# A change to a kernel

A Trainium2 kernel in raw Bass. Each change is traced through the code before it is run; then its result is given, and at the end why.

## The inputs

From the reference program:

~~~python
D_MODEL = 1024
BATCH = 1
SEQ = 2048
DEPTH = 1
DEC_BATCH = 8
DEC_SEQ = 8
PAST_LEN = 2048
PAGE_SIZE = 128
CONV_DIM = 1024
CONV_WIDTH = 3
N_HEADS = 8
N_KV_HEADS = 2
HEAD_DIM = 128
ATT_DIM = N_HEADS * HEAD_DIM
N_IDX_HEADS = 8
IDX_DIM = 64
TOPK_MAX = 256
Q_BLOCK = 128
EPS = 1e-6
NEG_INF = -1e30
kernel_name = "gated_conv_dsa_parallel_hybrid_step"
_drawn_inputs = setup_inputs
def setup_inputs(seed: int = 0) -> dict:
    key = jax.random.key(seed)
    ks = jax.random.split(key, 24)
    f32 = jnp.float32
    n_pages = PAST_LEN // PAGE_SIZE
    n_used = DEC_BATCH * n_pages
    n_phys = n_used + max(1, n_used // 4)
    p_cols = int(sum(_proj_sizes()))
    page_table = jax.random.permutation(ks[0], n_phys)[:n_used].reshape(DEC_BATCH, n_pages).astype(jnp.int32)
    nrm = lambda k, shape, s: jax.random.normal(k, shape, f32) * s
    return {
        "x_prompt": nrm(ks[1], (BATCH, SEQ, D_MODEL), 1.0),
        "x_sample": nrm(ks[2], (DEC_BATCH, DEC_SEQ, D_MODEL), 1.0),
        "c_prompt": nrm(ks[3], (BATCH, D_MODEL), 1.0),
        "c_sample": nrm(ks[4], (DEC_BATCH, D_MODEL), 1.0),
        "cache_k": nrm(ks[5], (DEPTH, n_phys, PAGE_SIZE, N_KV_HEADS, HEAD_DIM), 1.0),
        "cache_v": nrm(ks[6], (DEPTH, n_phys, PAGE_SIZE, N_KV_HEADS, HEAD_DIM), 1.0),
        "cache_kidx": nrm(ks[7], (DEPTH, n_phys, PAGE_SIZE, IDX_DIM), 1.0),
        "state_conv": nrm(ks[8], (DEPTH, DEC_BATCH, CONV_WIDTH - 1, CONV_DIM), 1.0),
        "page_table": page_table,
        "norm_g": 1.0 + nrm(ks[9], (DEPTH, D_MODEL), 0.05),
        "w_mod": nrm(ks[10], (DEPTH, D_MODEL, 3 * D_MODEL), 0.5 * D_MODEL ** -0.5),
        "b_mod": nrm(ks[11], (DEPTH, 3 * D_MODEL), 0.02),
        "w_in": nrm(ks[12], (DEPTH, D_MODEL, p_cols), D_MODEL ** -0.5),
        "conv_w": nrm(ks[13], (DEPTH, CONV_WIDTH, CONV_DIM), CONV_WIDTH ** -0.5),
        "q_norm": 1.0 + nrm(ks[14], (DEPTH, HEAD_DIM), 0.05),
        "k_norm": 1.0 + nrm(ks[15], (DEPTH, HEAD_DIM), 0.05),
        "w_proj_a": nrm(ks[16], (DEPTH, CONV_DIM, D_MODEL), CONV_DIM ** -0.5),
        "w_proj_b": nrm(ks[17], (DEPTH, ATT_DIM, D_MODEL), ATT_DIM ** -0.5),
        "w_out": nrm(ks[18], (DEPTH, D_MODEL, D_MODEL), D_MODEL ** -0.5),
    }
def setup_inputs(seed=0):
    import zlib
    import numpy as np
    out = dict(_drawn_inputs(seed))
    spreads = {}
    factors = {'cache_k': 6.474, 'cache_v': 5.188, 'cache_kidx': 5.534, 'q_norm': 8.0}
    for name, (base, spread) in spreads.items():
        noise = np.random.default_rng([zlib.crc32(name.encode()), seed]).standard_normal(out[name].shape)
        drawn = base * np.exp(spread * noise) if base else spread * noise
        out[name] = __import__('jax').numpy.asarray(drawn.astype(out[name].dtype))
    for name, factor in factors.items():
        out[name] = (out[name] * factor).astype(out[name].dtype)
    return out
~~~

## The kernel

This version passes the check below. Parts that the changes do not touch are left out, as marked.

~~~python
from contextlib import ExitStack
import numpy as np
import concourse.bass as bass
from concourse import mybir
F32, F32R = mybir.dt.float32, mybir.dt.float32r
BF16, F16 = mybir.dt.bfloat16, mybir.dt.float16
U32, I32 = mybir.dt.uint32, mybir.dt.int32
ALU = mybir.AluOpType
ACT = mybir.ActivationFunctionType
AX_X = mybir.AxisListType.X
P = 128
D = 1024
SEQ = 2048
# ... lines 14 to 19 left out
HEADS, KV, HD = 8, 2, 128
IH, ID = 8, 64
# ... lines 22 to 24 left out
TILE = 512
TILES = SEQ // TILE
BLOCKS = TILE // P
KC = D // P
# ... lines 29 to 34 stand in the diff
_at = 0
for _name, _size in SIZES:
    OFFSET[_name] = _at
# ... lines 38 to 44 stand in the diff
OUT_B = [("pb", f) for f in range(KC)]
OUT_Y = [("wo", f) for f in range(KC)]
GEMMS = [(t, n, f) for t in range(TILES) for n, f in PROJ_A + PROJ_B + OUT_B + OUT_Y]
NUMBER = {g: j for j, g in enumerate(GEMMS)}
def parts(t):
    return ("P", "S") if t == 0 else ("P",)
PRODUCTS = [(j, p) for j, (t, n, f) in enumerate(GEMMS) for p in parts(t)]
PBANK = {jp: i % 4 for i, jp in enumerate(PRODUCTS)}
# ... lines 53 to 55 left out
    def mark(self, *event):
        self.n += self.by
        self.values[event] = self.n
        return self.sem, self.by
# ... lines 60 to 62 left out
    def at(self, *event):
        return self.sem, self.values[event] if self.known else 1
    def end(self):
        return self.sem, max(self.values.values(), default=1)
def program(nc, ins, outs, plan):
    known = bool(plan)
    ctx = ExitStack()
    def signal(name, by=1):
        return Signal(ctx.enter_context(nc.semaphore(name)), plan.setdefault(name, {}), known, by)
    banks = plan.setdefault("banks", {})
    def bank(*key):
        return banks[key] if known else 4
# ... lines 75 to 77 left out
        at = cursor[0]
# ... lines 79 to 81 left out
    def at(name, shape, dt, offset):
        return nc.alloc_sbuf_tensor_at(name, shape, dt, offset=offset)
# ... lines 84 to 86 left out
    rKT, rV, rKH, rKL = region(16384), region(16384), region(8192), region(8192)
    rH, rW, rB, rM, rS = region(32768), region(24576), region(32768), region(16384), region(32768)
    KT = at("KT", [P, KV, SEQ], F32, rKT)
    V = at("V", [P, SEQ // P, KV * HD], F32, rV)
    KIH = at("KIH", [P, SEQ], F32R, rKH)
    KIL = at("KIL", [P, SEQ], F32R, rKL)
    HTH = at("HTH", [P, KC, TILE], F32R, rH)
    HTL = at("HTL", [P, KC, TILE], F32R, rH + 16384)
    LP = at("LP", [P, 2, 2, SEQ], F32, rH)
    BBH = at("BBH", [P, KC, TILE], F32R, rH)
# ... lines 97 to 102 stand in the diff
    RS = [at(f"RS{i}", [P, TILE], F32, rB + 2048 * (2 + i)) for i in range(2)]
    QO = [at(f"QO{i}", [P, TILE], F32, rB + 2048 * (4 + i)) for i in range(2)]
    KO = at("KO", [P, BLOCKS, P], F32, rB + 2048 * 6)
    KIO = at("KIO", [P, BLOCKS, ID], F32, rB + 2048 * 7)
    AS = at("AS", [P, 8, TILE], F32, rB + 16384)
    BAH = at("BAH", [P, KC, TILE], F32R, rB)
    BAL = at("BAL", [P, KC, TILE], F32R, rB + 16384)
# ... lines 110 to 116 left out
    MGH = at("MGH", [P, KC, TILE], F32R, rS)
    MGL = at("MGL", [P, KC, TILE], F32R, rS + 16384)
# ... lines 119 to 121 left out
    T = [at(f"T{i}", [P, TILE], F32, rT + 2048 * i) for i in range(5)]
# ... lines 123 to 129 left out
    ident = own("ident", [P, P])
# ... lines 131 to 142 left out
    LO, HI, MID, CNT, NEED, ABS = (small(24 + 6 * i, 5) for i in range(6))
# ... lines 144 to 146 left out
    RIN = small(84, 4).rearrange("p (u h) -> p u h", u=2)
    DUMMY = small(88, 1)
    GE = own("GE", [P, 5], U32)
# ... lines 150 to 160 stand in the diff
                       at("sKIH", [P, P], F32R, free_k[9] + 512), at("sKIL", [P, P], F32R, free_k[9] + 1024))
    sQI = at("sQI", [P, IH, NS], F32R, free_k[10])
    sWR = at("sWR", [P, NSEQ, IH, NNEW], F32, free_k[11])
    sV = at("sV", [NS, KV * HD], F32, rV + 4096)
# ... lines 165 to 169 left out
    sYT = [at(f"sYT{i}", [P, NS], F32, rV + 8832 + 256 * i) for i in range(2)]
    sKO = at("sKO", [NS, KV * HD], F32, rV + 9344)
    sKIO = at("sKIO", [NS, ID], F32, rV + 10368)
    sQT = at("sQT", [P, NS], F32, rV + 10624)
# ... lines 174 to 182 stand in the diff
    sST = at("sST", [P, RUN + 1, NS], F32, rS + 8192)
    sSC = at("sSC", [NS, PAST + NS], F32, rS + 8192 + 4352)
    sBX = at("sBX", [P, PAST + NS], F32, rS + 8192 + 4352 + 8448)
# ... lines 186 to 204 left out
    ps = [ctx.enter_context(nc.psum_tensor(f"ps{i}", [P, TILE], F32)) for i in range(8)]
# ... lines 206 to 209 left out
        signal(n) for n in ("biased", "conv_t", "conv_store", "constants_v", "xs_mod"))
    abs_values = plan.setdefault("abs_values", {})
    PAIRS = range(NSEQ // 2)
    PAGE_USES = [(what, 2 * u + e) for u in PAIRS for what in "kv" for e in range(2)]
# ... lines 214 to 226 left out
    ma_out = [signal(f"ma_out{i}", 16) for i in range(2)]
# ... lines 228 to 230 left out
    dve_step, pool_step, act_step = signal("dve_step"), signal("pool_step"), signal("act_step")
    silu_c, prep_t, prep_c = signal("silu_c"), signal("prep_t"), signal("prep_c")
    mod_mm, mod_ready = signal("mod_mm"), signal("mod_ready")
    sumsq, var, root_x, rstd, xnorm = (signal(n) for n in ("sumsq", "var", "root_x", "rstd", "xnorm"))
# ... lines 235 to 240 stand in the diff
    kx_t, kx_high, kx_split, s_idx, s_sum, s_score_t = (
# ... lines 242 to 249 stand in the diff
    gated, y_t, y_sum = signal("gated"), signal("y_t"), signal("y_sum")
    s_bx, s_bx_copy, s_kt, s_kt_copy, s_qk, s_logits, s_exp, s_pt, s_pt_copy, s_dg, s_pv, s_rb, s_attn, s_attn_z = (
        signal(n) for n in ("s_bx", "s_bx_copy", "s_kt", "s_kt_copy", "s_qk", "s_logits", "s_exp", "s_pt",
# ... lines 253 to 264 left out
        return src[0].rearrange("(k p) n -> p k n", p=P)[:, :, col:col + P]
    UNITS = [(b, pr) for b in range(BLOCKS) for pr in range(HEADS // 2)]
    PT_USES = [(t, u, c) for t in range(TILES) for u, (b, pr) in enumerate(UNITS) for c in range((BLOCKS * t + b + 2) // 2)]
# ... lines 268 to 273 stand in the diff
    s3 = lambda ap: ap.rearrange("p (s t) -> p s t", s=NSEQ)
    last_part = lambda t: parts(t)[-1]
    block = ctx.enter_context(nc.Block())
    @block.sync
    def _(sp):
        def load_w(j):
            if j >= len(GEMMS):
                return
            if j >= 3:
                sp.wait_ge(*product.at(j - 3, last_part(GEMMS[j - 3][0])))
# ... lines 284 to 289 left out
        def load_x(t):
            if t:
                sp.wait_ge(*attn_z.at(t - 1, UNITS[-1]))
            sp.dma_start(XN[:, :, :], ins["x_prompt"][0, t * TILE:(t + 1) * TILE].rearrange("(b p) d -> p b d", p=P)
                         ).then_inc(*x_in.mark(t, "P"))
            if t == 0:
                sp.dma_start(sXN[:, :], ins["x_sample"].rearrange("s t d -> (s t) d")).then_inc(*x_in.mark(t, "S"))
# ... lines 297 to 415 left out
    def _(act):
# ... lines 417 to 419 left out
        def split_high(j):
            if j < len(GEMMS):
                act.wait_ge(*w_in_[j % 3].at(j))
                act.activation(WH[j % 3][:, :, :], WR[j % 3][:, :, :], ACT.Copy).then_inc(*w_high.mark(j))
        act.wait_ge(*rows_in.at("all"))
        act.activation(C9[:, :], C9[:, :], ACT.Silu).then_inc(*silu_c.mark())
        def norm(t):
            act.wait_ge(*x_in.at(t, last_part(t)))
            for b in range(BLOCKS - 1):
                link(act.activation(JUNK[:, 0:D], XN[:, b, :], ACT.Square, accum_out=SS[:, b:b + 1]))
            b = BLOCKS - 1
            act.activation(JUNK[:, 0:D], XN[:, b, :], ACT.Square, accum_out=SS[:, b:b + 1]).then_inc(*sumsq.mark(t, "P"))
            if t == 0:
                act.wait_ge(*sumsq.at(t, "P"))
                act.activation(JUNK[0:NS, 0:D], sXN[:, :], ACT.Square, accum_out=NEED[0:NS, 0:1]).then_inc(*sumsq.mark(t, "S"))
            for p in parts(t):
                v, r, n = (SV, RT, P) if p == "P" else (NEED[:, 1:2], NEED[:, 2:3], NS)
                act.wait_ge(*var.at(t, p))
                act.activation(r[0:n], v[0:n], ACT.Sqrt).then_inc(*root_x.mark(t, p))
        def modulate(t):
            if t == 0:
                act.wait_ge(*mod_ready.at("AM"))
            for k in range(KC):
                act.wait_ge(*x_t.at(t, k))
                if k >= 2:
                    act.wait_ge(*h_ready.at(t, k - 2, "P"))
                elif t:
# ... lines 447 to 453 stand in the diff
                dst = (AS if p == "P" else sAS)[:, i % 8, :]
                act.wait_ge(*product.at(j, p))
                if i >= 8:
                    act.wait_ge(*a_done.at(t, i - 8, p))
# ... lines 458 to 461 left out
                if i in NORMED:
# ... lines 463 to 467 left out
                    act.activation(sq, src, ACT.Square).then_inc(*evac.mark(j, p))
                else:
                    act.activation(dst, src, ACT.Copy).then_inc(*evac.mark(j, p))
        def root_a(t, i):
# ... lines 472 to 474 left out
            for p in parts(t):
                act.wait_ge(*aux_done.at(t, i, p))
                if q >= 2:
                    act.wait_ge(*a_done.at(t, NORMED[q - 2], p))
                m = TILE if p == "P" else NS
                rs = (RS if p == "P" else sRS)[q % 2][:, :]
                act.activation(rs, ps[bank("aux", t, i, p)][:, 0:m], ACT.Sqrt, bias=EPSC, scale=1.0 / HD
# ... lines 482 to 487 stand in the diff
                        r = relus[0]
                        relus[0] += 1
# ... lines 490 to 494 left out
        def conv_taps(f):
            for p in parts(t):
                act.wait_ge(*u_ready.at(t, f, p))
                for w in (2, 1, 0):
                    if w == 0:
                        if f:
                            act.wait_ge(*ba_ready.at(t, f - 1, p))
# ... lines 502 to 507 left out
        def branch_high(f):
            for p in parts(t):
                act.wait_ge(*conv.at(t, f, p))
                if f == 0 and p == "P":
                    act.wait_ge(*q_out[0].at(t, HEADS - 2))
                    act.wait_ge(*q_out[1].at(t, HEADS - 1))
                    act.wait_ge(*k_out.at(t, 1))
                    act.wait_ge(*ki_out.at(t))
                    act.wait_ge(*a_done.at(t, len(PROJ_A) - 1, last_part(t)))
                if p == "P":
                    act.activation(BAH[:, f, :], T[0][:, :], ACT.Copy).then_inc(*ba_high.mark(t, f, p))
# ... lines 519 to 524 stand in the diff
                src = ps[PBANK[j, p]][:, 0:m]
                act.wait_ge(*product.at(j, p))
                tt = T if p == "P" else sT
                func = ACT.Copy
# ... lines 529 to 540 left out
                elif n == "ga":
                    if f >= 2:
                        act.wait_ge(*gate_mul.at(t, f - 2, p))
                    else:
                        act.wait_ge(*ba_ready.at(t, KC - 1, p))
                    dst, func = tt[1 + f % 2][:, :], ACT.Sigmoid
                elif n == "pa":
                    if f >= 2 and p == "P":
                        act.wait_ge(*ma_out[f % 2].at(t, f - 2))
# ... lines 550 to 595 left out
        def sample_attention():
            for u in PAIRS:
# ... lines 598 to 603 left out
                for m, (e, kv, c) in enumerate(KEY_GROUPS):
# ... lines 605 to 609 left out
                    act.activation(sKPT[:, c * TILE:(c + 1) * TILE], ps[5 + m % 2][:, :], ACT.Copy).then_inc(*s_kt_copy.mark(u, m))
# ... lines 611 to 620 left out
                act.activation(RB[0][:, 0:P], ps[7][:, P:2 * P], ACT.Copy).then_inc(*rb_copy.mark("S", u))
        def attend(t):
            for u in range(len(UNITS) + 1):
                if u < len(UNITS):
                    w = width(BLOCKS * t + UNITS[u][0])
                    for hh in range(2):
                        act.wait_ge(*row_max.at(t, u, hh))
# ... lines 628 to 630 left out
                        ins_.then_inc(*expd.mark(t, u, hh))
                if u >= 1:
                    v = u - 1
                    act.wait_ge(*rb.at(t, v))
# ... lines 635 to 640 stand in the diff
                act.wait_ge(*(attn_z.at(t, UNITS[-1]) if p == "P" else s_attn_z.at()))
            for k in range(KC):
                act.activation(BBH[:, k, :], BB[:, k, :], ACT.Copy).then_inc(*bb_high.mark(t, k, "P"))
# ... lines 644 to 649 stand in the diff
                act.wait_ge(*product.at(j, p))
                if n == "pb":
                    if f >= 2:
                        act.wait_ge(*mg_ready.at(t, f - 2, p))
                    act.activation((T if p == "P" else sT)[3 + f % 2][:, :], src, ACT.Copy).then_inc(*evac.mark(j, p))
                elif p == "P":
                    if f >= 2:
                        act.wait_ge(*y_t.at(t, f - 2, p))
                    act.activation(T[1 + f % 2][:, :], src, ACT.Copy, scale=MOD[:, 16 + f, 0:1]).then_inc(*evac.mark(j, p))
                else:
                    if f >= 2:
                        act.wait_ge(*y_t.at(t, f - 2, p))
                    act.activation(sYT[f % 2][:, :], src, ACT.Copy).then_inc(*evac.mark(j, p))
# ... lines 663 to 666 left out
        for t in range(TILES):
# ... lines 668 to 695 left out
                split_high(AFTER_PAGES[1])
            attend(t)
            attn_high(t)
# ... lines 699 to 707 stand in the diff
                evac_c(t, "wo", f, j)
                j += 1
            if t == 0:
                act.wait_ge(*conv_t.at("S"))
                for h in range(2):
                    ins_ = act.activation(sCO[:, h * TILE:(h + 1) * TILE], ps[bank("conv", "S", h)][0:2 * NSEQ, :], ACT.Copy)
                ins_.then_inc(*conv_store.mark("S"))
# ... lines 715 to 719 left out
    def _(pe):
        freed = {}
        count = [0]
        def claim(b):
            if b in freed:
                pe.wait_ge(*freed.pop(b))
        def aux(*key):
            b = 4 + count[0] % 4
            count[0] += 1
            banks[key] = b
            claim(b)
            return b
        def mm(out, lhsT, rhs, start=True, stop=True, **more):
            return pe.matmul(out, lhsT, rhs, start=start, stop=stop, **more)
# ... lines 734 to 755 left out
        freed[4] = prep_c.at("rows")
        freed[5] = prep_c.at("c")
        freed[6] = prep_c.at("state")
        freed[7] = mod_ready.at("AM")
        def turn_x(t):
            pe.wait_ge(*xnorm.at(t, last_part(t)))
# ... lines 762 to 767 left out
            if t == 0:
                b = aux("x_t", t, "S")
                for k in range(KC):
                    ins_ = turn(ps[b][:, k * NS:(k + 1) * NS], sXN[:, k * P:(k + 1) * P])
                ins_.then_inc(*x_t.mark(t, "S"))
                freed[b] = xs_mod.at()
# ... lines 774 to 803 stand in the diff
                m, blocks = (TILE, BLOCKS) if p == "P" else (NS, 1)
                src = (AS if p == "P" else sAS)[:, i % 8, :]
                rows = m // blocks
                pe.wait_ge(*evac.at(j, p))
                if i in NORMED:
                    b = aux("aux", t, i, p)
                    q = NORMED.index(i)
                    mm(ps[b][:, 0:m], ones[:, :], (SQ if p == "P" else sSQ)[q % 2][:, :]).then_inc(*aux_done.mark(t, i, p))
# ... lines 812 to 835 left out
        def turn_keys(t, i):
# ... lines 837 to 839 left out
            for p in parts(t):
# ... lines 841 to 846 left out
                ins_.then_inc(*aux_done.mark(t, "kT", f, p))
                freed[b] = a_done.at(t, i, p)
# ... lines 849 to 854 stand in the diff
                        mm(ps[b][:, 0:n], q, KIH[:, c:c + n], True, False)
                        mm(ps[b][:, 0:n], q, KIL[:, c:c + n], False, True).then_inc(*idx_done.mark(t, blk, h, c))
                        freed[b] = relu.at(relus[0])
                        relus[0] += 1
        relus = [0]
        def sample_index():
# ... lines 861 to 873 left out
            mm(ps[b][:, :], sKIL[:, :], sQI[:, :, :].rearrange("p h t -> p (h t)"), False, True).then_inc(*s_idx.mark("new"))
# ... lines 875 to 896 left out
        def sample_attention():
            for u in PAIRS:
# ... lines 899 to 956 left out
                mm(ps[7][:, P:2 * P], ones[:, :], DG[0][:, 0:P], skip_group_check=True).then_inc(*s_rb.mark(u))
                freed[7] = s_attn.at(u)
        ring = {"qk": 0, "tr": 0}
        def head_logits(t, u):
            blk, pr = UNITS[u]
            pe.wait_ge(*q_in[u % 2].at(t, u))
            for hh in range(2):
                for c, n in pieces(width(BLOCKS * t + blk)):
# ... lines 965 to 969 left out
                    ins_.then_inc(*qk.mark(t, u, hh, c))
                    freed[b] = logits.at(t, u, hh, c)
            qk.values[t, u] = qk.n
        def head_values(t, u):
# ... lines 974 to 976 left out
            def turn_p(c):
                b = 3 + ring["tr"] % 3
                ring["tr"] += 1
                banks["tr", t, u, c] = b
                claim(b)
                for kk in range(min(2, n - 2 * c)):
                    for hh in range(2):
# ... lines 984 to 990 stand in the diff
            turn_p(0)
# ... lines 992 to 998 stand in the diff
                    k = 2 * c + kk
                    ins_ = mm(ps[acc][:, 0:256], V[:, k, (pr // 2) * HD:(pr // 2 + 1) * HD],
                              T[p_slot(t, u, c)][:, kk * 256:(kk + 1) * 256], k == 0, k == n - 1)
                ins_.then_inc(*pv.mark(t, u, c))
            pv.values[t, u] = pv.n
            pe.wait_ge(*diag.at(t, u))
            mm(ps[acc][:, 256:512], ones[:, :], DG[u % 2][:, :]).then_inc(*rb.mark(t, u))
            freed[acc] = attn.at(t, u)
        def turn_y(t, f, j):
            for p in parts(t):
                b = aux("y", t, f, p)
                if p == "P":
                    pe.wait_ge(*evac.at(j, p))
# ... lines 1012 to 1020 left out
        freed[3] = mod_ready.at("gate")
# ... lines 1022 to 1064 left out
    def _(dve):
# ... lines 1066 to 1071 left out
        dve.wait_ge(*prep_t.at("state"))
        dve.tensor_copy(sHS[:, :, :, :].rearrange("p k s w -> p (k s w)"), ps[6][:, 0:128]).then_inc(*prep_c.mark("state"))
        dve.wait_ge(*prep_t.at("c"))
# ... lines 1075 to 1080 stand in the diff
                                   tokens.unsqueeze(2).to_broadcast([NS, 2, HEADS, NNEW]))
        ins_.then_inc(*constants_v.mark("sel"))
        dve.wait_ge(*piece.at())
# ... lines 1084 to 1089 left out
        def norm(t):
            for p in parts(t):
                if p == "P":
                    s, v, rt, r1, r2, n = SS, SV, RT, R1, R2, P
                else:
                    s, v, rt, r1, r2, n = NEED[:, 0:1], NEED[:, 1:2], NEED[:, 2:3], NEED[:, 3:4], NEED[:, 4:5], NS
                s, v, rt, r1, r2 = s[0:n], v[0:n], rt[0:n], r1[0:n], r2[0:n]
                dve.wait_ge(*sumsq.at(t, p))
                dve.tensor_scalar(v, s, 1.0 / D, EPS, ALU.mult, ALU.add).then_inc(*var.mark(t, p))
                dve.wait_ge(*root_x.at(t, p))
                link(dve.reciprocal(r1, rt))
                link(dve.tensor_tensor(r2, r1, r1, ALU.mult))
                link(dve.tensor_tensor(r2, r2, v, ALU.mult))
                link(dve.tensor_scalar(r2, r2, -0.5, 1.5, ALU.mult, ALU.add))
                link(dve.tensor_tensor(r1, r1, r2, ALU.mult))
                if p == "P":
                    for b in range(BLOCKS):
                        ins_ = dve.tensor_scalar(XN[:, b, :], XN[:, b, :], r1[:, b:b + 1], None, ALU.mult)
                else:
                    ins_ = dve.tensor_scalar(sXN[:, :], sXN[:, :], r1, None, ALU.mult)
                ins_.then_inc(*xnorm.mark(t, p))
# ... lines 1111 to 1117 left out
        def modulate(t):
            for k in range(KC):
                dve.wait_ge(*x_mod.at(t, k))
                if t and k == 0:
                    dve.wait_ge(*product.at(len(GEMMS) // TILES * t - KC - 1, last_part(t - 1)))
                dve.tensor_copy(HTH[:, k, :], T[3 + k % 2][:, :]).then_inc(*h_high.mark(t, k, "P"))
            if t == 0:
                dve.wait_ge(*x_t.at(t, "S"))
                v4 = lambda ap: ap.rearrange("p (k s t) -> p k s t", k=KC, s=NSEQ)
                tmp = v4(T[0][:, :])
                bc = lambda ap: ap[:, :, 1:9].unsqueeze(3).to_broadcast([P, KC, NSEQ, NNEW])
# ... lines 1129 to 1135 stand in the diff
                prompt = p == "P"
                m, blocks = (TILE, BLOCKS) if prompt else (NS, 1)
                rows = m // blocks
                src = (AS if prompt else sAS)[:, i % 8, :]
                if n == "ki":
                    dve.wait_ge(*evac.at(j, p))
                    hi, lo = (KIH, KIL) if prompt else (sKIH, sKIL)
                    cols = [slice(t * TILE, (t + 1) * TILE)] if prompt else [slice(0, NS), slice(NS, 2 * NS)]
                    if not prompt:
                        dve.tensor_copy(sW8[:, :], src[ID:ID + IH, :]).then_inc(*w8_ready.mark(t, p))
# ... lines 1146 to 1202 left out
                else:
                    dve.wait_ge(*evac.at(j, p))
                    hi = (T[1] if prompt else sT[1])[:, 0:m]
# ... lines 1206 to 1256 left out
        def select(t):
# ... lines 1258 to 1287 left out
            for row, n, c, name in rows:
                hi, lo, need = HI[0:n, c:c + 1], LO[0:n, c:c + 1], NEED[0:n, c:c + 1]
# ... lines 1290 to 1325 left out
        def mask_logits(t, u):
# ... lines 1327 to 1330 left out
            for hh in range(2):
                for x, (c, n) in enumerate(runs):
                    dve.wait_ge(*qk.at(t, u, hh, c))
                    ins_ = dve.tensor_tensor_reduce(LP[:, u % 2, hh, c:c + n], ps[bank("qk", t, u, hh, c)][:, 0:n],
                                                    scores(t)[:, blk, c:c + n], 1.0, -3e38, ALU.add, ALU.max,
                                                    PM[:, u % 2, hh, x:x + 1])
                    ins_.then_inc(*logits.mark(t, u, hh, c))
                dve.wait_ge(*logits.at(t, u, hh, runs[-1][0]))
                dve.tensor_reduce(NM[:, u % 2, hh:hh + 1], PM[:, u % 2, hh, 0:len(runs)], AX_X, ALU.max, negate=True
                                  ).then_inc(*row_max.mark(t, u, hh))
        def finish(t, u):
            blk, pr = UNITS[u]
            dve.wait_ge(*rb_copy.at(t, u))
            dve.tensor_tensor(BB[:, 2 * pr:2 * pr + 2, blk * P:(blk + 1) * P],
                              ps[6 + u % 2][:, 0:256].rearrange("p (h q) -> p h q", h=2),
                              RB[u % 2][:, :].rearrange("p (h q) -> p h q", h=2), ALU.mult).then_inc(*attn.mark(t, u))
        def attend(t):
            dve.wait_ge(*gate_mul.at(t, KC - 1, "P"))
            dve.wait_ge(*biased.at(t, index_blocks(t)[-1]))
            dve.wait_ge(*product.at(len(GEMMS) // TILES * t + len(PROJ_A) + len(PROJ_B) - 1, last_part(t)))
            mask_logits(t, 0)
            for u in range(len(UNITS)):
                if u + 1 < len(UNITS):
                    mask_logits(t, u + 1)
                dve.wait_ge(*expd.at(t, u, 1))
                link(dve.reciprocal(RIN[:, u % 2, :], SUM[:, u % 2, :]))
                if u >= 2:
                    dve.wait_ge(*rb.at(t, u - 2))
                for hh in range(2):
                    ins_ = dve.tensor_scalar(DG[u % 2][:, hh * P:(hh + 1) * P], ident[:, :], RIN[:, u % 2, hh:hh + 1], None, ALU.mult)
# ... lines 1361 to 1370 stand in the diff
                    finish(t, u - 1)
            finish(t, len(UNITS) - 1)
        def merge(t, f, j):
            for p in parts(t):
                x = (T if p == "P" else sT)[3 + f % 2][:, :]
                gate = (GB if p == "P" else sGB)[:, f, :]
                dve.wait_ge(*evac.at(j, p))
# ... lines 1378 to 1380 left out
                link(dve.tensor_tensor(x, x, T[1 + f % 2][:, :] if p == "P" else sMA[:, f, :], ALU.add))
                dve.tensor_copy((MGH if p == "P" else sMGH)[:, f, :], x).then_inc(*merged.mark(t, f, p))
# ... lines 1383 to 1396 left out
        def gate_sample(f, j):
            dve.wait_ge(*evac.at(j, "S"))
# ... lines 1399 to 1406 left out
        for t in range(TILES):
# ... lines 1408 to 1416 left out
                sample_attention()
            attend(t)
# ... lines 1419 to 1427 stand in the diff
                    gate_sample(f, j)
                if f:
# ... lines 1430 to 1433 left out
    def _(pool):
# ... lines 1435 to 1438 left out
        pool.affine_select(out=ident[:, :], in_=ident[:, :], compare_op=ALU.not_equal, fill=1.0, base=0,
                           pattern=[[-1, P]], channel_multiplier=1).then_inc(*constants.mark("ident"))
# ... lines 1441 to 1458 left out
        def gather_pages(n):
            what, s = PAGE_USES[n]
            if n < 3:
                pool.wait_ge(*product.at(AFTER_PAGES[0] - 1, "S"))
            else:
                before, q = PAGE_USES[n - 3]
                pool.wait_ge(*(s_kt.at(q // 2, 8 * (q % 2) + 7) if before == "k" else s_pv.at(q // 2, q % 2)))
            gather(sPG[n % 3][:, :, :].rearrange("p i d -> p (i d)"), ins["cache_" + what][0].rearrange("n p h d -> n p (h d)"),
                   s, pg_in[n % 3].mark(what, s))
        def h_low(t):
            for k in range(KC):
                pool.wait_ge(*h_high.at(t, k, "P"))
                pool.tensor_tensor(HTL[:, k, :], T[3 + k % 2][:, :], HTH[:, k, :].bitcast(F32), ALU.subtract
# ... lines 1472 to 1479 stand in the diff
                row = scores(t)[:, b, 0:width(i)]
                if b in index_blocks(t):
                    pool.wait_ge(dve_step.sem, abs_values[t, b] if known else 1)
                else:
                    link(pool.memset(row, 0.0))
                pool.affine_select(out=row[:, i * P:], in_=row[:, i * P:], compare_op=ALU.is_ge, fill=NEG, base=0,
                                   pattern=[[-1, P]], channel_multiplier=1).then_inc(*causal.mark(t, b))
            if t == 0:
                pool.wait_ge(dve_step.sem, abs_values[t, "S"] if known else 1)
                new = sSC[:, PAST:PAST + NS]
                v = new.rearrange("p (s t) -> p s t", s=NSEQ)
                link(pool.affine_select(out=new, in_=new, compare_op=ALU.is_ge, fill=NEG, base=0, pattern=[[-1, NS]],
                                        channel_multiplier=1))
                pool.affine_select(out=v, in_=v, compare_op=ALU.is_ge, fill=NEG, base=NNEW - 1, pattern=[[NNEW, NSEQ], [0, NNEW]],
                                   channel_multiplier=-1).then_inc(*causal.mark(t, "S"))
            causal.values[t,] = causal.n
        def conv_input(f, j):
            for p in parts(t):
                pool.wait_ge(*evac.at(j, p))
# ... lines 1499 to 1530 left out
                pool.tensor_tensor(x if p == "P" else sMA[:, f, :], x, g, ALU.mult).then_inc(*gate_mul.mark(t, f, p))
# ... lines 1532 to 1537 left out
        def attn_low(t):
            for k in range(KC):
                pool.wait_ge(*bb_high.at(t, k, "P"))
                pool.tensor_tensor(BBL[:, k, :], BB[:, k, :], BBH[:, k, :].bitcast(F32), ALU.subtract).then_inc(*bb_ready.mark(t, k, "P"))
                if t == 0:
                    pool.wait_ge(*bb_high.at(t, k, "S"))
                    pool.tensor_tensor(sBBL[:, k, :], sBB[:, k, :], sBBH[:, k, :].bitcast(F32), ALU.subtract
                                       ).then_inc(*bb_ready.mark(t, k, "S"))
        def merge_low(t, f):
            for p in parts(t):
                pool.wait_ge(*merged.at(t, f, p))
                x = (T if p == "P" else sT)[3 + f % 2][:, :]
                hi, lo = (MGH, MGL) if p == "P" else (sMGH, sMGL)
                pool.tensor_tensor(lo[:, f, :], x, hi[:, f, :].bitcast(F32), ALU.subtract).then_inc(*mg_ready.mark(t, f, p))
# ... lines 1552 to 1558 left out
        for t in range(TILES):
            j = len(GEMMS) // TILES * t
            for i in range(len(PROJ_A)):
                split_low(j + 2)
                j += 1
# ... lines 1564 to 1573 stand in the diff
                if n == "za":
                    convolve(f, j)
                if n == "uh" and f:
# ... lines 1577 to 1582 left out
            if t == 0:
# ... lines 1584 to 1588 left out
                pool.tensor_tensor(sBB[:, :, :], sBB[:, :, :], sSZB[:, :, :], ALU.mult).then_inc(*s_attn_z.mark())
# ... lines 1590 to 1622 left out
~~~

## The check

Each version is built for the chip and then run in the instruction-level simulator with its race detector on. The run must end, and the outputs must be finite and agree with the reference within bounds. A version can fail by a data race, a semaphore race, a deadlock, NaN or inf, wrong values, a read of memory that it has not written, or a refusal by the build. The simulator fills memory that was never written with NaN and refuses most reads of bytes that still belong to an earlier tile.

## Change 1, to the kernel above

~~~diff
--- before.py
+++ after.py
@@ -29,6 +29,7 @@
 NS = NSEQ * NNEW
 HALF = NS // 2
 STEPS = 28
+ACT_COPIES = 3
 SIZES = [("uh", 1024), ("ub", 1024), ("uc", 1024), ("za", 1024), ("q", 1024), ("k", 256), ("v", 256),
          ("qi", 512), ("ki", 64), ("wi", 8), ("zb", 1024), ("ga", 1024), ("gb", 1024)]
 OFFSET = {}
@@ -38,7 +39,7 @@
     _at += _size
 WIDTH = _at
 PROJ_A = [("ki", 0)] + [("k", h) for h in range(KV)] + [("v", h) for h in range(KV)] \
-    + [("qi", i) for i in range(IH // 2)] + [("q", h) for h in range(HEADS)]
+    + [("q", h) for h in range(HEADS)] + [("qi", i) for i in range(IH // 2)]
 PROJ_B = [(n, f) for f in range(KC) for n in ("uh", "uc", "ub", "za")] \
     + [(n, f) for f in range(KC) for n in ("ga", "pa")] \
     + [("zb", f) for f in range(KC)] + [("gb", f) for f in range(KC)]
@@ -97,6 +98,7 @@
     BBL = at("BBL", [P, KC, TILE], F32R, rH + 16384)
     WR = [at(f"WR{i}", [P, KC, P], F32, rW + 8192 * i) for i in range(3)]
     WL = [at(f"WL{i}", [P, KC, P], F32R, rW + 8192 * i) for i in range(3)]
+    WLH = [at(f"WLH{i}", [P, 2, KC, P], F32R, rW + 8192 * i) for i in range(3)]
     WH = [at(f"WH{i}", [P, KC, P], F32R, rW + 8192 * i + 4096) for i in range(3)]
     XN = at("XN", [P, BLOCKS, D], F32, rB)
     SQ = [at(f"SQ{i}", [P, TILE], F32, rB + 2048 * i) for i in range(2)]
@@ -150,11 +152,11 @@
     LT = own("LT", [P, 5], U32)
     free_k = [rKT + 2048, rKT + 4096, rKT + 6144, rKT + 10240, rKT + 12288, rKT + 14336,
               rKH + 2048, rKH + 4096, rKH + 6144, rKL + 2048, rKL + 4096, rKL + 6144]
-    sHTH, sHTL = at("sHTH", [P, KC, NS], F32R, free_k[0]), at("sHTL", [P, KC, NS], F32R, free_k[1])
-    sMGH, sMGL = at("sMGH", [P, KC, NS], F32R, free_k[0]), at("sMGL", [P, KC, NS], F32R, free_k[1])
-    sBAH, sBAL = at("sBAH", [P, KC, NS], F32R, free_k[2]), at("sBAL", [P, KC, NS], F32R, free_k[3])
-    sBBH, sBBL = at("sBBH", [P, KC, NS], F32R, free_k[2]), at("sBBL", [P, KC, NS], F32R, free_k[3])
-    sSZB, sGB = at("sSZB", [P, KC, NS], F32, free_k[4]), at("sGB", [P, KC, NS], F32, free_k[5])
+    sHT, sMG = at("sHT", [P, KC, 2 * NS], F32R, free_k[0]), at("sMG", [P, KC, 2 * NS], F32R, free_k[0])
+    sBA, sBB2 = at("sBA", [P, KC, 2 * NS], F32R, free_k[3]), at("sBB2", [P, KC, 2 * NS], F32R, free_k[3])
+    (sHTH, sHTL), (sMGH, sMGL), (sBAH, sBAL), (sBBH, sBBL) = (
+        (a[:, :, 0:NS], a[:, :, NS:2 * NS]) for a in (sHT, sMG, sBA, sBB2))
+    sSZB, sGB = at("sSZB", [P, KC, NS], F32, free_k[2]), at("sGB", [P, KC, NS], F32, free_k[5])
     sMA, sBB = at("sMA", [P, KC, NS], F32, free_k[6]), at("sBB", [P, KC, NS], F32, free_k[7])
     sQ = at("sQ", [P, NSEQ, HEADS, NNEW], F32, free_k[8])
     sKT, sKIH, sKIL = (at("sKT", [P, KV, NS], F32, free_k[9]),
@@ -174,9 +176,11 @@
     sW8 = at("sW8", [IH, NS], F32, rV + 10880)
     sCO = at("sCO", [2 * NSEQ, D], F32, rM + 8192)
     CO = at("CO", [2, D], F32, rM + 12288)
-    sSQ = [at(f"sSQ{i}", [P, NS], F32, rV + 12928 + 256 * i) for i in range(2)]
-    sRS = [at(f"sRS{i}", [P, NS], F32, rV + 13440 + 256 * i) for i in range(2)]
-    sAS = at("sAS", [P, 8, NS], F32, rV + 13952)
+    sSQ = [at(f"sSQ{i}", [P, NS], F32, rV + 13184 + 256 * i) for i in range(2)]
+    sRS = [at(f"sRS{i}", [P, NS], F32, rV + 13696 + 256 * i) for i in range(2)]
+    sAS = at("sAS", [P, 8, NS], F32, rV + 14208)
+    sRAW = at("sRAW", [P, 2, P], F32, rV + 12160)
+    PAIR = at("PAIR", [P, NS], F32, free_k[9] + 1536)
     sXN = at("sXN", [NS, D], F32, rM)
     sYO = at("sYO", [NS, D], F32, rM)
     SC0 = at("SC0", [P, BLOCKS, TILE], F32, rS)
@@ -235,6 +239,7 @@
     x_t, x_mod, h_high, h_ready = (signal(n) for n in ("x_t", "x_mod", "h_high", "h_ready"))
     w_high, w_split = signal("w_high"), signal("w_split")
     product, evac = signal("product"), signal("evac")
+    s_parts, s_parts_copy = signal("s_parts"), signal("s_parts_copy")
     aux_done, root, kt_ready, w8_ready, a_done = (
         signal(n) for n in ("aux_done", "root", "kt_ready", "w8_ready", "a_done"))
     idx_done, relu, scored, causal, mask = (signal(n) for n in ("idx_done", "relu", "scored", "causal", "mask"))
@@ -242,8 +247,8 @@
         signal(n) for n in ("kx_t", "kx_high", "kx_split", "s_idx", "s_sum", "s_score_t"))
     u_ready, taps, conv, ba_high, ba_ready, gate_mul = (
         signal(n) for n in ("u_ready", "taps", "conv", "ba_high", "ba_ready", "gate_mul"))
-    qk, logits, row_max, expd, diag, p_t, p_copy, pv, rb, rb_copy, attn, attn_z = (
-        signal(n) for n in ("qk", "logits", "row_max", "expd", "diag", "p_t", "p_copy", "pv", "rb",
+    qk, logits, row_max, expd, diag, p_t, p_copy, p_copy_a, pv, rb, rb_copy, attn, attn_z = (
+        signal(n) for n in ("qk", "logits", "row_max", "expd", "diag", "p_t", "p_copy", "p_copy_a", "pv", "rb",
                             "rb_copy", "attn", "attn_z"))
     bb_high, bb_ready = signal("bb_high"), signal("bb_ready")
     merged, mg_high, mg_ready = signal("merged"), signal("mg_high"), signal("mg_ready")
@@ -268,6 +273,12 @@
     PT_NUMBER = {use: n for n, use in enumerate(PT_USES)}
     p_use = lambda *use: PT_NUMBER[use]
     p_slot = lambda *use: PT_NUMBER[use] % 3
+    on_act = lambda c: c < ACT_COPIES
+    p_copied = lambda t, u, c: (p_copy_a if on_act(c) else p_copy).at(t, u, c)
+    def p_free(engine, t, u, c):
+        before = p_use(t, u, c) - 3
+        if before >= 0 and PT_USES[before][0] == t:
+            engine.wait_ge(*pv.at(*PT_USES[before]))
     scores = lambda t: SC0 if t == 0 else SC
     index_blocks = lambda t: [b for b in range(BLOCKS) if width(BLOCKS * t + b) > TOPK]
     NORMED = [i for i, (n, f) in enumerate(PROJ_A) if n in ("k", "q")]
@@ -447,7 +458,13 @@
                     act.wait_ge(*mg_ready.at(t - 1, KC - 2 + k, "P"))
                 act.activation(T[3 + k % 2][:, :], ps[bank("x_t", t, k)][:, :], ACT.Identity,
                                bias=MOD[:, k, 0:1], scale=AM[:, k, 0:1]).then_inc(*x_mod.mark(t, k))
+        def parts_out(t, j):
+            if t == 0:
+                act.wait_ge(*s_parts.at(j))
+                act.activation(sRAW[:, :, :].rearrange("p l c -> p (l c)"), ps[bank("parts", j)][:, 0:2 * P], ACT.Copy
+                               ).then_inc(*s_parts_copy.mark(j))
         def evac_a(t, i, j):
+            parts_out(t, j)
             n, f = PROJ_A[i]
             for p in parts(t):
                 m = TILE if p == "P" else NS
@@ -482,6 +499,7 @@
                                ).then_inc(*root.mark(t, i, p))
         relus = [0]
         def index_relu(t):
+            act.wait_ge(*a_done.at(t, len(PROJ_A) - 1, last_part(t)))
             for b in index_blocks(t):
                 for h in range(IH):
                     for c, n in pieces(width(BLOCKS * t + b)):
@@ -519,6 +537,7 @@
                 else:
                     act.activation(sBAH[:, f, :], sT[0][:, :], ACT.Copy).then_inc(*ba_high.mark(t, f, p))
         def evac_b(t, i, j):
+            parts_out(t, j)
             n, f = PROJ_B[i]
             for p in parts(t):
                 m = TILE if p == "P" else NS
@@ -635,6 +654,18 @@
                     if v >= 2:
                         act.wait_ge(*attn.at(t, v - 2))
                     act.activation(RB[v % 2][:, :], ps[6 + v % 2][:, 256:512], ACT.Copy).then_inc(*rb_copy.mark(t, v))
+                if u < len(UNITS):
+                    n = BLOCKS * t + UNITS[u][0] + 1
+                    for c in range((n + 1) // 2):
+                        if on_act(c):
+                            act.wait_ge(*p_t.at(t, u, c))
+                            if u == 0 and c == 0:
+                                act.wait_ge(*ma_out[0].at(t, KC - 2))
+                                act.wait_ge(*ma_out[1].at(t, KC - 1))
+                            p_free(act, t, u, c)
+                            m = 256 * min(2, n - 2 * c)
+                            act.activation(T[p_slot(t, u, c)][:, 0:m], ps[bank("tr", t, u, c)][:, 0:m], ACT.Copy
+                                           ).then_inc(*p_copy_a.mark(t, u, c))
         def attn_high(t):
             act.wait_ge(*pv.at(t, len(UNITS) - 1))
             for p in parts(t):
@@ -644,6 +675,7 @@
                 if t == 0:
                     act.activation(sBBH[:, k, :], sBB[:, k, :], ACT.Copy).then_inc(*bb_high.mark(t, k, "S"))
         def evac_c(t, n, f, j):
+            parts_out(t, j)
             for p in parts(t):
                 m = TILE if p == "P" else NS
                 src = ps[PBANK[j, p]][:, 0:m]
@@ -699,9 +731,10 @@
             for f in range(KC):
                 split_high(j + 2)
                 evac_c(t, "pb", f, j)
+                if f == 4 and t + 1 < TILES:
+                    norm(t + 1)
                 j += 1
             if t + 1 < TILES:
-                norm(t + 1)
                 modulate(t + 1)
             for f in range(KC):
                 split_high(j + 2)
@@ -774,30 +807,38 @@
         def products(j):
             t, n, f = GEMMS[j]
             pe.wait_ge(*w_split.at(j))
-            for p in parts(t):
-                if p == "P":
-                    hi, lo = {"pa": (BAH, BAL), "pb": (BBH, BBL), "wo": (MGH, MGL)}.get(n, (HTH, HTL))
-                    m = TILE
-                else:
-                    hi, lo = {"pa": (sBAH, sBAL), "pb": (sBBH, sBBL), "wo": (sMGH, sMGL)}.get(n, (sHTH, sHTL))
-                    m = NS
-                b = PBANK[j, p]
-                claim(b)
+            if t == 0:
+                operand = {"pa": sBA, "pb": sBB2, "wo": sMG}.get(n, sHT)
+                b = aux("parts", j)
                 for k in range(KC):
                     if (n, f) == PROJ_A[0]:
-                        pe.wait_ge(*h_ready.at(t, k, "P") if p == "P" else h_ready.at(t, "S"))
-                    elif (n, f) == ("pa", 0):
-                        pe.wait_ge(*ba_ready.at(t, k, p))
-                    elif (n, f) == ("pb", 0):
-                        pe.wait_ge(*bb_ready.at(t, k, p))
-                    elif (n, f) == ("wo", 0):
-                        pe.wait_ge(*mg_ready.at(t, k, p))
-                    out = ps[b][:, 0:m]
-                    mm(out, WH[j % 3][:, k, :], hi[:, k, :], k == 0, False)
-                    mm(out, WH[j % 3][:, k, :], lo[:, k, :], False, False)
-                    ins_ = mm(out, WL[j % 3][:, k, :], hi[:, k, :], False, k == KC - 1)
-                ins_.then_inc(*product.mark(j, p))
-                freed[b] = evac.at(j, p)
+                        pe.wait_ge(*h_ready.at(t, "S"))
+                    elif f == 0 and n in ("pa", "pb", "wo"):
+                        pe.wait_ge(*{"pa": ba_ready, "pb": bb_ready, "wo": mg_ready}[n].at(t, k, "S"))
+                    ins_ = mm(ps[b][:, 0:2 * P], operand[:, k, :], WLH[j % 3][:, :, k, :], k == 0, k == KC - 1)
+                ins_.then_inc(*s_parts.mark(j))
+                freed[b] = s_parts_copy.at(j)
+            hi, lo = {"pa": (BAH, BAL), "pb": (BBH, BBL), "wo": (MGH, MGL)}.get(n, (HTH, HTL))
+            b = PBANK[j, "P"]
+            claim(b)
+            for k in range(KC):
+                if (n, f) == PROJ_A[0]:
+                    pe.wait_ge(*h_ready.at(t, k, "P"))
+                elif f == 0 and n in ("pa", "pb", "wo"):
+                    pe.wait_ge(*{"pa": ba_ready, "pb": bb_ready, "wo": mg_ready}[n].at(t, k, "P"))
+                out = ps[b][:, :]
+                mm(out, WH[j % 3][:, k, :], hi[:, k, :], k == 0, False)
+                mm(out, WH[j % 3][:, k, :], lo[:, k, :], False, False)
+                ins_ = mm(out, WL[j % 3][:, k, :], hi[:, k, :], False, k == KC - 1)
+            ins_.then_inc(*product.mark(j, "P"))
+            freed[b] = evac.at(j, "P")
+            if t == 0:
+                pe.wait_ge(*s_parts_copy.at(j))
+                b = PBANK[j, "S"]
+                claim(b)
+                mm(ps[b][:, 0:NS], sRAW[:, 0, :], PAIR[:, :], True, False)
+                mm(ps[b][:, 0:NS], sRAW[:, 1, :], PAIR[:, :], False, True).then_inc(*product.mark(j, "S"))
+                freed[b] = evac.at(j, "S")
         def after_a(t, i, j):
             n, f = PROJ_A[i]
             for p in parts(t):
@@ -849,6 +890,8 @@
         def index(t):
             for blk in index_blocks(t):
                 for h in range(IH):
+                    if h % 2 == 0:
+                        pe.wait_ge(*a_done.at(t, PROJ_A.index(("qi", h // 2)), "P"))
                     for c, n in pieces(width(BLOCKS * t + blk)):
                         b = aux("idx", t, blk, h, c)
                         q = QI[:, h, blk * P:(blk + 1) * P]
@@ -984,7 +1027,7 @@
                         k = 2 * c + kk
                         ins_ = turn(ps[b][:, (2 * kk + hh) * P:(2 * kk + hh + 1) * P], LP[:, u % 2, hh, k * P:(k + 1) * P])
                 ins_.then_inc(*p_t.mark(t, u, c))
-                freed[b] = p_copy.at(t, u, c)
+                freed[b] = p_copied(t, u, c)
             groups = (n + 1) // 2
             for hh in range(2):
                 pe.wait_ge(*expd.at(t, u, hh))
@@ -992,7 +1035,7 @@
             for c in range(groups):
                 if c + 1 < groups:
                     turn_p(c + 1)
-                pe.wait_ge(*p_copy.at(t, u, c))
+                pe.wait_ge(*p_copied(t, u, c))
                 if c == 0:
                     claim(acc)
                 for kk in range(min(2, n - 2 * c)):
@@ -1075,6 +1118,8 @@
         dve.tensor_copy(SCT[:, :, :].rearrange("p k c -> p (k c)"), ps[5][:, 0:72]).then_inc(*prep_c.mark("c"))
         dve.memset(HALO[:, :, :], 0.0).then_inc(*constants_v.mark("halo"))
         dve.wait_ge(*constants.at("all"))
+        for e in range(2):
+            ins_ = dve.tensor_copy(PAIR[e * NS:(e + 1) * NS, :], ident[e * NS:(e + 1) * NS, e * NS:(e + 1) * NS])
         for u in PAIRS:
             tokens = ident[0:NS, 2 * u * NNEW:2 * (u + 1) * NNEW].rearrange("p (s t) -> p s t", s=2)
             ins_ = dve.tensor_copy(sSEL[u // 2][:, u % 2, :].rearrange("p (s h t) -> p s h t", s=2, h=HEADS),
@@ -1129,7 +1174,7 @@
                 link(dve.tensor_tensor(tmp, v4(ps[bank("x_t", t, "S")][:, :]), bc(AM), ALU.mult))
                 dve.tensor_tensor(tmp, tmp, bc(MOD[:, 0:8, :]), ALU.add).then_inc(*xs_mod.mark())
                 dve.wait_ge(*xs_mod.at())
-                dve.tensor_copy(sHTH[:, :, :].rearrange("p k t -> p (k t)"), T[0][:, :]).then_inc(*h_high.mark(t, "S"))
+                dve.tensor_copy(sHTH[:, :, :], T[0][:, :].rearrange("p (k t) -> p k t", k=KC)).then_inc(*h_high.mark(t, "S"))
         def item_a(t, i, j):
             n, f = PROJ_A[i]
             for p in parts(t):
@@ -1361,10 +1406,10 @@
                 ins_.then_inc(*diag.mark(t, u))
                 n = BLOCKS * t + UNITS[u][0] + 1
                 for c in range((n + 1) // 2):
+                    if on_act(c):
+                        continue
                     dve.wait_ge(*p_t.at(t, u, c))
-                    before = p_use(t, u, c) - 3
-                    if before >= 0 and PT_USES[before][0] == t:
-                        dve.wait_ge(*pv.at(*PT_USES[before]))
+                    p_free(dve, t, u, c)
                     m = 256 * min(2, n - 2 * c)
                     dve.tensor_copy(T[p_slot(t, u, c)][:, 0:m], ps[bank("tr", t, u, c)][:, 0:m]).then_inc(*p_copy.mark(t, u, c))
                 if u:
@@ -1419,9 +1464,10 @@
             j += len(PROJ_B)
             for f in range(KC):
                 merge(t, f, j)
+                if f == 4 and t + 1 < TILES:
+                    norm(t + 1)
                 j += 1
             if t + 1 < TILES:
-                norm(t + 1)
                 modulate(t + 1)
             for f in range(KC):
                 if t == 0:
@@ -1472,8 +1518,8 @@
                                    ).then_inc(*h_ready.mark(t, k, "P"))
             if t == 0:
                 pool.wait_ge(*h_high.at(t, "S"))
-                pool.tensor_tensor(sHTL[:, :, :].rearrange("p k t -> p (k t)"), T[0][:, :],
-                                   sHTH[:, :, :].rearrange("p k t -> p (k t)").bitcast(F32), ALU.subtract).then_inc(*h_ready.mark(t, "S"))
+                pool.tensor_tensor(sHTL[:, :, :], T[0][:, :].rearrange("p (k t) -> p k t", k=KC),
+                                   sHTH[:, :, :].bitcast(F32), ALU.subtract).then_inc(*h_ready.mark(t, "S"))
         def fill_future(t):
             for b in range(BLOCKS):
                 i = BLOCKS * t + b
@@ -1564,10 +1610,11 @@
             if t == 0:
                 for s in range(2, NSEQ):
                     gather_index_keys(s)
-            fill_future(t)
             for i in range(len(PROJ_B)):
                 if j + 2 not in AFTER_PAGES:
                     split_low(j + 2)
+                if i == 1:
+                    fill_future(t)
                 n, f = PROJ_B[i]
                 if n == "uc":
                     conv_input(f, j)
~~~

### Trace

1. Hunks in order:
   - `ACT_COPIES = 3`; `PROJ_A` puts `q` before `qi`.
   - `WLH` spans `WL` and `WH`.
   - `sHT`, `sMG`, `sBA`, `sBB2` pack hi and lo; `sSZB` moves.
   - `sSQ`, `sRS`, `sAS` move; `sRAW` and `PAIR` are new.
   - Semaphores `s_parts`, `s_parts_copy`, `p_copy_a` are new; `p_copied` and `p_free` are helpers.
   - ACT: `parts_out` in all three evacuations, an `index_relu` wait, P-transposed copies, and `norm(t + 1)` at `f == 4`.
   - PE: `products` rewritten, `index` waits, `p_copied`.
   - DVE: `PAIR` writes, 3-D `sHTH`, copies skipped for c < 3, `norm` moved.
   - Pool: 3-D `sHTL`, `fill_future` moved to `i == 1`.

2. `WLH`. `WL` is 8*128*4 = 4096 bytes at `rW + 8192*i` and `WH` sits at +4096. `WLH[:, l, k, :]` therefore has l=0 as WL and l=1 as WH. Every writer of these bytes uses an F32R view, and PE waits `w_split.at(j)`. A reload of the slot waits `product.at(j - 3, last_part(...))`. At t=0 that is the "S" product, issued after the parts matmuls. The Trainium skill's TensorE page states that matmuls complete in program order, so the slot is free by then.

3. Arithmetic. The stationary operand `operand[:, k, :]` is [128, 128]: columns 0..63 hi tokens, 64..127 lo. The moving operand has 256 columns. The output is [128, 256] F32, 1024 bytes, within one bank. The second stage takes `sRAW[:, l, :]` as lhsT and `PAIR` [128, 64] as rhs. The result adds rows q and q+64, then adds both l. That is hi*WL + lo*WL + hi*WH + lo*WH, the old sum plus a tiny term. Values hold.

4. Addresses. `sHT` is 8*128*4 = 4096 bytes at rKT+2048..6144, the old slots 0 and 1. `sBA` is rKT+10240..14336, old slots 3 and 4. `sSZB` takes rKT+6144..8192, vacated by the old `sBAH`; `sGB` stays at 14336. Tile 0 of `KT` uses 0..2048 and 8192..10240, so it is disjoint. `sRAW` is rV+12160..13184, `sSQ` to 13696, `sRS` to 14208, `sAS` to 16256, below 16384. `sW8` ends at 11136. Whether a buffer lies in 11136..12928 is in lines 165 to 169, left out. `PAIR` is rKL+3584..3840, after `sKIL`, which ends at +1536, and before slot 10 at +2048.

5. Is `PAIR` written before its first read? DVE copies `ident[e*64:..., e*64:...]` after `constants.at("all")`, with equal start partitions 0 and 64. PE reaches it only after `h_ready.at(t, "S")`, which follows a later DVE `h_high` on a strict FIFO queue. The overwrite comes with `KIL` columns 512..1023 at t=1, after `evac` of a tile 1 product, later than the last "S" product. Ordered on both sides.

6. `sRAW` has one buffer. PE j=0: parts, `s_parts`, P product, wait `s_parts_copy.at(0)`, S product. ACT: `parts_out(0)`, evacuate P, then wait `product.at(0, "S")`. Only then does `parts_out(1)` write. A middle j=40 and the last `wo` 7 behave alike, since all three evacuations call it. There is no overwrite during a read.

7. Can the new PE wait close a cycle? `parts_out(t, j)` stands before any wait of its own evacuation. It needs only `s_parts(j)`, issued before the P product. The aux ring gets one more claim per j. For a `q` item the order is parts(i), auxP, auxS, parts(i+1), so the bank four back belongs to an older item whose root follows an already evacuated product. For `pa` 0, PE waits `ba_ready` S for k=7 first. ACT's `ga` 0 evacuation already requires `ba_ready.at(t, KC - 1, p)`. The `wo` and `pb` waits concern finished merges and copies. The surrounding loop bodies are left out; the printed part shows no cycle.

8. `qi` last. `NORMED` and indices are computed from the list. PE now waits `a_done` of `("qi", h // 2)` at h=0,2,4,6. ACT waits the last `a_done` before its relus overwrite shared buffers. `branch_high` uses `len(PROJ_A) - 1` and still names the last DVE item. Closed.

9. Copies of P transposed. At t=0 the groups number at most 2, so all go to ACT. At t=3, n=16 gives 8 groups: c 0..2 on ACT, 3..7 on DVE. DVE c=3 waits `pv` of c=0 through `p_free`; ACT c=0 of the next unit waits `pv` of c=5. Bank release and the PV wait both use `p_copied`. ACT waits `ma_out` for both parities before the first T write.

10. A wait disappears: DVE no longer observes `p_t(u-1)` when all copies are on ACT. May `mask_logits(t, u + 1)` overwrite `LP[:, (u+1)%2]` while PE still transposes unit u-1? It waits `qk.at(t, u+1, ...)` before each write. With one unit of lookahead, `head_logits(u+1)` follows `head_values(u-1)` on PE, and completion is in order. The PE loop is left out, but the two-slot `q_in` and `LP` fit that order.

11. Does the copy loop deadlock? ACT at u copies after `rb(t, u-1)`, which PE issues at the end of `head_values(u-1)`. `rb_copy(v)` needs `attn(v-2)`, finished by DVE at iteration v-1. DVE `finish(u-1)` needs `rb_copy(u-1)`, issued before ACT's copies of u. No cycle.

12. `norm(t + 1)` at `f == 4`. ACT evacuates `pb` 4 and squares `XN`; DVE merges 4 and then waits `sumsq`. Both engines place it at the same point, so `var` and `root_x` meet. `XN` loads after `attn_z`. Two things remain open. `JUNK`'s address is left out: at this point only `mg_ready` 2 is observed, against 5 before. The place of `load_x` in the sync queue is left out too; behind a wait for product `pb` 5 or later it would hang. Neither fault is shown.

13. `fill_future` at `i == 1`. Pool first splits weights for B2 and B3, which need ACT through B0. Printed ACT lines there do not wait on `causal`. Its consumer only gets it later.

14. `sHTH` and `sHTL` writes: both sides are [128, 8, 64] with matching order, in SBUF, legal for DVE and Pool.

15. Forecast: no printed line yields a certain fault. The riskiest new access is the DVE write of `LP` without its former `p_t` wait, closed by `dve.wait_ge(*qk.at(t, u, hh, c))`. Residual risk lies in the moved `norm` and the unseen layout near rV+12160. A pass is expected.

Verdict before the run: it passes the check (chance of passing: 75 in 100).

### Result

The version read memory that it had not written, or went out of bounds.

~~~text
RuntimeError: Attempt to read data for sbuf tensor WLH0_64 (id: 21) accessed memory that's potentially conflicting with
  - WL0_61 (line 84, 
~~~

## Trying a fix

The printed message refuses a read through `WLH0` because the bytes conflict with `WL0`; it is cut inside the `WL0` entry. Step 2 found the bytes aligned: `WL` is 4096 bytes at `rW + 8192 * i`, `WH` starts 4096 further, and `WLH` covers both. But these are three allocations. The splits write through `WH` and, likely in the left-out `split_low`, `WL`. The bytes therefore belong to those tensors when the added matmul reads `WLH[j % 3][:, :, k, :]`. The `WLH` line set this off. The repair must give writer and readers one tensor. Making `WL` and `WH` slices of `WLH` covers every use, even left-out ones, and keeps the 256-column matmul. `sHTH`, `sMGH`, `sBAH`, `sBBH` and their low halves are already slices of their packed tensors, and `sRAW` and `PAIR` are written under their own names.

~~~diff
--- before.py
+++ after.py
@@ -98,7 +98,7 @@
     BBL = at("BBL", [P, KC, TILE], F32R, rH + 16384)
     WR = [at(f"WR{i}", [P, KC, P], F32, rW + 8192 * i) for i in range(3)]
-    WL = [at(f"WL{i}", [P, KC, P], F32R, rW + 8192 * i) for i in range(3)]
     WLH = [at(f"WLH{i}", [P, 2, KC, P], F32R, rW + 8192 * i) for i in range(3)]
-    WH = [at(f"WH{i}", [P, KC, P], F32R, rW + 8192 * i + 4096) for i in range(3)]
+    WL = [w[:, 0, :, :] for w in WLH]
+    WH = [w[:, 1, :, :] for w in WLH]
     XN = at("XN", [P, BLOCKS, D], F32, rB)
     SQ = [at(f"SQ{i}", [P, TILE], F32, rB + 2048 * i) for i in range(2)]
~~~

Both halves are now written as `WLH`, so the wide read and the narrow reads meet bytes of their own tensor. Addresses, 8192 bytes per slot, dtypes and waits stay the same. `WR` still overlays the low half, but it is read before the low split replaces it, as before. Slicing a slice already works for `sHTH`. The remaining risk is a second fault hidden behind this early stop, above all in the moved `norm` or the unseen layout; a pass is more likely. Chance of passing: 66 in 100.

The patched version passed the check.

The pass confirms that one tensor for writers and reader satisfies the check; the patched version was not run on a chip. The patch only quiets the check: addresses, instructions and waits stay the same, and it gives up no overlap and no part of the change. "covers every use, even left-out ones" and the `WR` order in the forecast guess at left-out lines. No other place to mend shows, and the pass proves no hunk alone.

## Why change 1 failed

The deciding rule is that the simulator ties written bytes to the allocated tensor they were written through, not to their address alone. It comes from the check's text ("refuses most reads of bytes that still belong to an earlier tile") and from the message. Before the change, `products` read the split weights as `WH[j % 3]` and `WL[j % 3]`, and `split_high` wrote through the same name `WH[j % 3]`, so no read crossed allocations.

By the printed addresses and the `w_split` wait, a chip should read the right data even without the repair; this was not run, and it rests on `split_low`, whose lines are left out.

The trace in hindsight. Step 2 went wrong. It claimed that "Every writer of these bytes uses an F32R view", which does not fit the raw weights: `WR` is an F32 tensor at `rW + 8192 * i`, the bytes of `WL`, and `split_high` reads the loaded weights from it. It then closed on matching addresses, dtype and the `w_split.at(j)` wait, as if equal addresses made equal tensors. It did not ask under which allocated name the bytes were written, although the check's text calls for that. The contrast stood in the same diff, where `sHTH`, `sHTL` and the others become slices `a[:, :, 0:NS]` and `a[:, :, NS:2 * NS]` of the tensor that PE reads; step 4 recounted only their bytes.

Step 15 said that "no printed line yields a certain fault", which is false, since the `WLH` line and its read in `products` are printed. It named the `LP` write and the moved `norm` among the main risks. The patched version keeps both unchanged.

To carry over. When a change adds a second allocated name over bytes that other names fill, check that the writer and the reader go through the same allocation. Equal addresses, dtype and a semaphore wait do not satisfy this simulator's ownership check.
